# A change to a kernel

A Trainium2 kernel in Tile for eight cores. Each change is traced through the code before it is run; then its result is given, and at the end why.

## The inputs

From the reference program:

~~~python
D_MODEL = 1024
BATCH = 1
SEQ = 512
DEPTH = 2
GRID_W = 64
GLA_HEADS = 4
GLA_DK = 64
GLA_DV = 128
GLA_RANK = 16
GLA_TAU = 16.0
GLA_CHUNK = 64
NA_HEADS = 8
NA_DH = 64
WIN_H = 8
WIN_W = 16
Q_BLOCK_W = 16
K_BLOCK_W = 32
N_EXPERTS = 32
N_GROUPS = 4
EXPERTS_PER_GROUP = N_EXPERTS // N_GROUPS
TOP_K = 2
D_EXPERT = 512
MOE_BLOCK = 128
GLA_QK_W = GLA_HEADS * GLA_DK
GLA_V_W = GLA_HEADS * GLA_DV
NA_W = NA_HEADS * NA_DH
MIX_W = GLA_V_W + NA_W
IN_W = 2 * GLA_QK_W + 2 * GLA_V_W + 2 * GLA_RANK + 3 * NA_W
EPS = 1e-6
NEG = -1e30
kernel_name = "hybrid_gla_natten_grouped_moe_encoder"
_drawn_inputs = setup_float32
def setup_float32(seed: int = 0) -> dict:
    key = jax.random.key(0)
    ks = jax.random.split(key, 20)
    nrm = lambda k, s: jax.random.normal(k, s, jnp.float32)
    D = D_MODEL
    return {
        "x": nrm(ks[0], (BATCH, SEQ, D)),
        "c": nrm(ks[1], (BATCH, D)),
        "w_ada": nrm(ks[2], (DEPTH, D, 6 * D)) * (0.5 * D ** -0.5),
        "b_ada": nrm(ks[3], (DEPTH, 6 * D)) * 0.02,
        "attn_norm": 1.0 + 0.05 * nrm(ks[4], (DEPTH, D)),
        "ffn_norm": 1.0 + 0.05 * nrm(ks[5], (DEPTH, D)),
        "w_in": nrm(ks[6], (DEPTH, D, IN_W)) * D ** -0.5,
        "gla_gate_w": nrm(ks[7], (DEPTH, 2, GLA_RANK, GLA_QK_W)) * GLA_RANK ** -0.5,
        "gla_gate_b": 0.1 * nrm(ks[8], (DEPTH, 2, GLA_QK_W)),
        "gla_out_norm": 1.0 + 0.05 * nrm(ks[9], (DEPTH, GLA_DV)),
        "na_q_norm": 1.0 + 0.05 * nrm(ks[10], (DEPTH, NA_DH)),
        "na_k_norm": 1.0 + 0.05 * nrm(ks[11], (DEPTH, NA_DH)),
        "na_rpb": 0.02 * nrm(ks[12], (DEPTH, NA_HEADS, 2 * WIN_H - 1, 2 * WIN_W - 1)),
        "w_out": nrm(ks[13], (DEPTH, MIX_W, D)) * MIX_W ** -0.5,
        "router_w": nrm(ks[14], (D, N_EXPERTS)) * D ** -0.5,
        "router_b": 0.01 * nrm(ks[15], (N_EXPERTS,)),
        "w1": nrm(ks[16], (DEPTH, N_EXPERTS, D, D_EXPERT)) * D ** -0.5,
        "w3": nrm(ks[17], (DEPTH, N_EXPERTS, D, D_EXPERT)) * D ** -0.5,
        "w2": nrm(ks[18], (DEPTH, N_EXPERTS, D_EXPERT, D)) * D_EXPERT ** -0.5,
    }
def setup_float32(seed=0):
    import zlib
    import numpy as np
    out = dict(_drawn_inputs(seed))
    spreads = {}
    factors = {'na_q_norm': 8.0, 'na_k_norm': 4.388, 'na_rpb': 8.0}
    for name, (base, spread) in spreads.items():
        noise = np.random.default_rng([zlib.crc32(name.encode()), seed]).standard_normal(out[name].shape)
        drawn = base * np.exp(spread * noise) if base else spread * noise
        out[name] = __import__('jax').numpy.asarray(drawn.astype(out[name].dtype))
    for name, factor in factors.items():
        out[name] = (out[name] * factor).astype(out[name].dtype)
    return out
def setup_inputs():
    return {k: jnp.asarray(v).astype(jnp.bfloat16) for k, v in setup_float32(0).items()}
~~~

## The kernel

This version passes the check below. Parts that the changes do not touch are left out, as marked.

~~~python
import numpy as np
import ml_dtypes
import concourse.bass as bass
from concourse import mybir
F32 = mybir.dt.float32
BF = mybir.dt.bfloat16
U16 = mybir.dt.uint16
FP = mybir.dt.float16
ACTF = mybir.ActivationFunctionType
ALU = mybir.AluOpType
AX = mybir.AxisListType
RG = [list(range(8))]
C = 64
I32 = mybir.dt.int32
EPS = 1e-6
NEG = -1e30
BLK = [0, 8, 24, 32]
def input_shard_spec():
    eight = ("core_a", "core_b", "hbm")
    return {
        "gla_gate_w": (None, None, None, ("core_a", "core_b")),
        "gla_gate_b": (None, None, ("core_a", "core_b")),
        "na_rpb": (None, eight, None, None),
        "w1": (None, eight, None, None),
        "w3": (None, eight, None, None),
        "w2": (None, eight, None, None),
    }
def _consts():
# ... lines 29 to 56 left out
    for k, v in cols.items():
        v = np.asarray(v, np.float32)
        off[k] = (o, o + v.shape[1])
        o += v.shape[1]
        arrs.append(v)
    nam = np.asarray(cols_nam, np.float32).astype(ml_dtypes.bfloat16)
    return np.concatenate(arrs, 1).astype(ml_dtypes.bfloat16), off, nam
DUMP = None
def kernel(tc, ins, outs):
# ... lines 66 to 70 left out
    with st:
        EN = mybir.EngineType
# ... lines 73 to 78 left out
        def T(shape, dt=F32, tag=None, bufs=None, name=None):
            return sb.tile(list(shape), dt, tag=tag or name, name=name or tag, bufs=bufs)
        def PS(name="b", dt=F32):
            return ps.tile([128, 512 if dt == F32 else 1024], dt, tag="b", name=name)
        def dump(nm, ap):
            if DUMP is not None and nm in DUMP:
                dd = nc.dram_tensor("d_" + nm, list(ap.shape), ap.dtype)
                sp.dma_start(out=dd[tuple(slice(None) for _ in ap.shape)], in_=ap)
        def mm(out, lhsT, rhs, start, stop, **kw):
            return pe.matmul(out, lhsT, rhs, start=start, stop=stop, skip_group_check=True, **kw)
        wmz = T([128, 128], BF, name="wmz")
        dve.memset(wmz[:], 0.0)
        wps = pw.tile([128, 512], F32, name="wps")
        def warm(n):
            for _ in range(n):
                mm(wps[:].rearrange("p (a c) -> p a c", a=4), wmz[:], wmz[:].unsqueeze(1).to_broadcast([128, 4, 128]), True, True)
# ... lines 95 to 100 left out
        for nm, v in (("ones", 1.0), ("bones", 1.0), ("bd64", 1.0 / 64)):
            b_ = T([128, 128], BF, name="c" + nm)
            if nm == "ones":
                pool.memset(b_[:], v)
            else:
                pool.memset(b_[:], 0.0)
                for h in range(2):
                    pool.memset(b_[64 * h:64 * h + 64, 64 * h:64 * h + 64], v)
            built[nm] = b_[:]
        def CC(k):
            if k in built:
                return built[k]
            return cst[:, coff[k][0]:coff[k][1]]
        ident, ones = CC("ident"), CC("ones")
        def gate(dma, on):
            tc.add_manual_dep(dma.ins, on.ins.name, mybir.DependencyInfo(mybir.DependencyClass.Sync, mybir.DependencyReason.DATA), reason="load order")
        pend, hist, win = [], [], [0]
        def ld(out, in_):
            d = sp.dma_start(out=out, in_=in_)
            while pend:
                gate(d, pend.pop())
            if win[0]:
                if len(hist) >= win[0]:
                    gate(d, hist[-win[0]])
                hist.append(d)
            return d
        def after(inst):
            pend[:] = [inst]
        zt = T([16, 64], BF, name="zt")
        pool.memset(zt[:], 0.0)
        rpb = [nc.dram_tensor(f"rpbpad{l}", [16, 64], BF) for l in range(2)]
        xtok = T([128, 4, 1024], BF, tag="g8", bufs=4, name="xtok")
        def load_wada(l, part):
            n, off = ((256, 0), (512, 2048))[part]
            w = T([128, 8, n], BF, tag=f"wada{part}")
            src = ins["w_ada"][l].rearrange("(p k) c -> p k c", p=128)
            for h in range(2 + 2 * part):
                q = 4 - 2 * part
                ld(w[:, q * h:q * h + q], src[:, q * h:q * h + q, bass.ds(pid * n + off, n)])
            return w
        def load_fm1(l, w):
            src = ins["w_in"][l].rearrange("(k p) c -> p k c", p=128)
            w["fm"] = T([128, 8, 3, 128], BF, tag="wfm")
            ld(w["fm"][:, :, 1, 0:64], src[:, :, bass.ds(pid * 64 + 1568, 64)])
            ld(w["fm"][:, :, 1, 64:128], src[:, :, bass.ds(pid * 64 + 2080, 64)])
# ... lines 146 to 158 left out
        def load_gw(l, w):
            ld(w["gw"][0:16, 0:64], ins["gla_gate_w"][l, 0])
            ld(w["gw"][16:32, 64:128], ins["gla_gate_w"][l, 1])
            ld(w["gb"][:], ins["gla_gate_b"][l].rearrange("a b -> (a b)").unsqueeze(0))
        def load_win_b(l, w, between=lambda: None):
            src = ins["w_in"][l].rearrange("(k p) c -> p k c", p=128)
            hg = (pid // 2) * 64
            if "fm" not in w:
                load_fm1(l, w)
            ld(w["zv"][:, :, 128:192], src[:, :, bass.ds(pid * 64 + 512, 64)])
            ld(w["zv"][:, :, 192:256], src[:, :, bass.ds(hg + 256, 64)])
            between()
            ld(w["fm"][:, :, 0, 0:64], src[:, :, bass.ds(hg, 64)])
            ld(w["fm"][:, :, 2, 0:64], src[:, :, bass.ds(pid * 64 + 1024, 64)])
            ld(w["fm"][:, :, 2, 64:128], src[:, :, bass.ds(pid * 64 + 2592, 64)])
        def dup_win(w):
            pool.tensor_copy(w["fm"][:, :, 0, 64:128], w["zv"][:, :, 192:256])
        def load_wout(l):
            big = T([128, 4, 4, 1024], BF, tag="w2b", name="wout")
            w = big[:, 0:2].rearrange("p a k c -> p (a k) c")
            for h in range(2):
                src = ins["w_out"][l, h * 512:(h + 1) * 512].rearrange("(s p) c -> p s c", p=64)
                for g in range(4):
                    ld(w[h * 64:h * 64 + 64, 2 * g:2 * g + 2], src[:, 2 * g:2 * g + 2])
            return w
        def load_mats(l, ws, *which, hs=(0, 4)):
            for e, i in which:
                nm = ("w1", "w3", "w2")[i]
                n = (8, 8, 4)[i]
                if nm not in ws:
                    ws[nm] = T([128, 4, n, 4096 // n], BF, tag=nm + "b", name=nm)
                src = ins[nm][l, e].rearrange("(k p) c -> p k c", p=128)
                for h in range(*hs):
                    q = n // 4
                    ld(ws[nm][:, e, q * h:q * h + q], src[:, q * h:q * h + q])
        def ldx(t, eng):
            eng.dma_start(out=xtok[:, t], in_=ins["x"][0].rearrange("(t p) f -> p t f", p=128)[:, t])
# ... lines 196 to 211 left out
        for l in range(2):
            pool.dma_start(out=rpb[l][:, :], in_=zt[:])
        class Exch:
            def __init__(self, outs_, n):
                self.st = ExitStack()
                self.cc = self.st.enter_context(tc.collective(replica_groups=RG, shared_outs=outs_, sems=n))
                self.i, self.q = 0, []
            def send(self, out, in_, **kw):
                sem = self.cc.sems[self.i]
                self.i += 1
                inc = self.cc.remote_dma_broadcast_einops(out, in_, remote_sem=sem, **kw)
                self.q.append((sem, inc, out))
                return len(self.q) - 1
            def wait(self, j):
                sem, inc, out = self.q[j]
                self.cc.wait_inc(sem, inc, acquire=[out])
            def close(self):
                self.st.close()
        dum = T([1, 8], F32, name="dum")
        def tick():
            return pool.memset(dum[:], 0.0)
        mda = T([128, 8, 2], F32, tag="mod0", bufs=2)
        ex0 = Exch([mda[:]], 1)
        idh = T([128, 128], FP, name="idh")
        pool.tensor_copy(idh[:], ident)
        Sc = T([128, 4, 64], BF, name="Sc")
        pool.memset(Sc[:], 0.0)
        PT = T([128, 4, 512], BF, name="PT")
        y4 = T([128, 512], BF, name="y4")
        pool.memset(PT[64:128, 2], 0.0)
        pool.memset(PT[0:64, 3], 0.0)
        send = T([128, 8, 128], BF, name="send")
        pool.memset(send[:], 0.0)
        for l in range(2):
            pool.dma_start(out=rpb[l][0:15, 16:47], in_=ins["na_rpb"][l, 0])
# ... lines 247 to 249 left out
        def sq_act(t, lo, hi, c):
            junk = T([128, 1024], BF, tag="f2", bufs=8, name="junk")
            act.activation(junk[:, lo:hi], xtok[:, t, lo:hi], ACTF.Square, accum_out=ss4[:, c:c + 1])
        def sq_dve(t, lo, hi, c):
            junk = T([128, 1024], BF, tag="f2", bufs=8, name="junk")
            dve.scalar_tensor_tensor(junk[:, lo:hi], xtok[:, t, lo:hi], 1.0, xtok[:, t, lo:hi], ALU.mult, ALU.mult, accum_out=ss4[:, c:c + 1])
# ... lines 256 to 259 left out
        def xnorm(t):
            return dve.tensor_scalar(xn[:, t], xtok[:, t], rs4[:, t:t + 1], None, ALU.mult)
# ... lines 262 to 267 left out
        def mod_mv(l, w, part, cp=dve.tensor_copy):
            n = (2, 4)[part]
            mp = PS("mp")
            for k in range(8):
                for j in range(n):
                    mm(mp[:, j:j + 1], w[:, k, j * 128:(j + 1) * 128], cact[:, k:k + 1], k == 0 and j == 0, k == 7)
            ms = T([128, n], F32, tag=f"modsend{part}", bufs=2)
            return ms, cp(ms[:], mp[:, 0:n])
        def mod_half(mp, w, k0, k1):
            for k in range(k0, k1):
                for j in range(4):
                    mm(mp[:, j:j + 1], w[:, k, j * 128:(j + 1) * 128], cact[:, k:k + 1], k == 0 and j == 0, k == 7)
        MODP = dict(repeat="R p j -> S p R j")
        def mod_post(l, part, mod):
            n = (2, 4)[part]
            mv = mod[:].rearrange("p r j -> p (r j)")
            o = 48 * l + 16 * part
            dve.tensor_tensor(mv, mv, bcol[:, o:o + 8 * n], ALU.add)
            return mv
        def mod_a(l, mod):
            mv = mod_post(l, 0, mod)
            s1 = T([128, 8], F32, tag="s1", bufs=2)
            dve.scalar_tensor_tensor(s1[:], mv[:, 8:16], 1.0, vcol[:, 8 * l:8 * l + 8], ALU.add, ALU.mult)
            return dict(sh1=mv[:, 0:8], s1=s1)
        def mod_b(l, mod, d):
            mv = mod_post(l, 1, mod)
            d.update(g1=mv[:, 0:8], sh2=mv[:, 8:16], sc2=mv[:, 16:24], g2=mv[:, 24:32])
        def mod_c(l, d):
            s2 = T([128, 8], F32, tag="s2", bufs=2)
            dve.scalar_tensor_tensor(s2[:], d["sc2"], 1.0, vcol[:, 16 + 8 * l:24 + 8 * l], ALU.add, ALU.mult)
            wr = T([128, 8, 32], F32, tag="wr", bufs=1)
            pool.tensor_tensor(wr[:], rw32[:], s2[:].unsqueeze(2).to_broadcast([128, 8, 32]), ALU.mult)
            cp = PS("cp")
            for k in range(8):
                mm(cp[0:64, 0:32], d["sh2"][:, k:k + 1].to_broadcast([128, 64]), rw32[:, k, :], k == 0, k == 7)
            cvec = T([64, 32], F32, tag="cvec", bufs=2)
            dve.tensor_copy(cvec[:], cp[0:64, 0:32])
            d["s2"], d["wr"], d["cvec"] = s2, wr, cvec
        def prep_wz_a(w, mid=lambda: None):
            tp = PS("tp", BF)
            for k in range(8):
                pe.transpose(tp[0:32, k * 128:(k + 1) * 128], w["lf"][:, k, :], ident)
            mid()
            lt = T([32, 8, 128], BF, tag="f2", bufs=8, name="lt")
            act.copy(lt[:], tp[0:32, :].rearrange("p (k c) -> p k c", k=8))
            return lt
        def prep_wz_b(w, lt):
            zps = []
            for h in range(2):
                zp = PS("zp")
                for k in range(4):
                    mm(zp[:, k * 128:(k + 1) * 128], lt[:, 4 * h + k, :], w["gw"][:], True, True)
                zps.append(zp)
            return zps
        def prep_wz_c(w, zps, engs):
            for h in range(2):
                engs[h](w["zv"][:, 4 * h:4 * h + 4, 0:128], zps[h][:].rearrange("p (k c) -> p k c", k=4))
        hpt = [PS("hp", FP) for _ in range(4)]
        hps = [hpt[k // 2][:, (k % 2) * 512:(k % 2) * 512 + 512] for k in range(8)]
        def hp_t(t):
            for k in range(8):
                pe.transpose(hps[k][:, t * 128:t * 128 + 128], xn[:, t, k * 128:(k + 1) * 128], idh[:])
# ... lines 330 to 341 left out
        hp_t(1)
        msa, ia = mod_mv(0, wada0, 0, act.copy)
        ex0.send(mda[:], msa[:], **MODP)
        ex0.wait(0)
        ex0.close()
        pe.transpose(vp[:, 64:160], brow[:], ident[0:96, 0:96])
        pe.transpose(vp[:, 0:16], vrow[:], ident[0:16, 0:16])
        act.copy(vcol[:, 0:16], vp[:, 0:16])
        act.copy(bcol[:], vp[:, 64:160])
        lt0 = prep_wz_a(win0)
        hp_t(2)
# ... lines 353 to 358 left out
        def f_mid():
            ld(vrow2[16:18, 0:64], ins["na_q_norm"][:, :])
            ld(vrow2[16:18, 64:128], ins["na_k_norm"][:, :])
            ld(cst[:, 128:], cdram[:, 128:])
            ld(nam[:], namd[:, :])
        load_win_b(0, win0, f_mid)
        biasT = []
        for l in range(2):
            bt = T([128, 8, 64], BF, tag="h1", bufs=10, name="biasT")
            for b in range(2):
                base = rpb[l][0:1, 8 * b:8 * b + 1]
                src = bass.AP(base.tensor, base.offset, [[64, 8], [1, 8], [1, 512]])
                pool.dma_start(out=bt[64 * b:64 * b + 64].rearrange("p a c -> p (a c)"), in_=src)
            biasT.append(bt)
        ld(vrow2[0:16], ins["ffn_norm"][:, :].rearrange("l (k p) -> (l k) p", p=128))
        for h in range(2):
# ... lines 375 to 387 left out
        for k in range(8):
            if k in (0, 1, 7):
                act.activation(hT[:, k, :], hps[k], ACTF.Identity, bias=mod0["sh1"][:, k:k + 1], scale=mod0["s1"][:, k:k + 1])
            else:
                dve.tensor_scalar(hT[:, k, :], hps[k], mod0["s1"][:, k:k + 1], mod0["sh1"][:, k:k + 1], ALU.mult, ALU.add)
        prep_wz_c(win0, zps0, (act.copy, dve.tensor_copy))
        dup_win(win0)
        rw32 = T([128, 8, 32], F32, name="rw32")
# ... lines 396 to 406 left out
        def gap0():
            mod_b(0, md[0], mod0)
            xp = PS("xp", BF)
            for k in range(8):
                pe.transpose(xp[:, k * 64:(k + 1) * 64], xo_tok[:, k * 128:(k + 1) * 128], ident[0:64, 0:64])
            act.copy(xT0[:], xp[:, 0:512].rearrange("p (k t) -> p k t", k=8))
            rbp = PS("rbp")
            mm(rbp[0:64, 0:32], ones[0:1, 0:64], rbrow[:], True, True)
            dve.tensor_copy(rbb[:], rbp[0:64, 0:32])
            warm(2)
            mod_c(0, mod0)
            warm(2)
        def gap1():
            warm(4)
            mod_b(1, md[1], mod1)
            mod_c(1, mod1)
            warm(3)
        def mixer(l, hT, w, bt, gap, hook, hook2):
            def fm(i, mid_=lambda: None, mid2=lambda: None):
                o = PS("fm")
                for k in ((0, 2, 1, 3, 4, 5, 7, 6) if l == 0 and i == 1 else range(8)):
                    rhs = hT[:, k, :]
                    if i >= 1:
                        rhs = rhs.rearrange("p (r b c) -> p b r c", r=8, b=8)
                    if k == 4:
                        mid_()
                    if k == 6 and i == 2:
                        mid2()
                    mm(o[:], w["fm"][:, k, i, :], rhs, k == 0, k == (6 if l == 0 and i == 1 else 7))
                return o
            nap = fm(1)
# ... lines 438 to 448 left out
            def zvt(t):
                o = zv[t // 2][:, (t % 2) * 256:(t % 2) * 256 + 256]
                for k in range(8):
                    mm(o, hT[:, k, t * 128:(t + 1) * 128], w["zv"][:, k, :], k == 0, False)
                mm(o[:, 0:128], ones[0:1, 0:128], w["gb"][:], False, True)
# ... lines 454 to 466 left out
            act.activation(zah(0), zh[0], ACTF.Abs)
            act.copy(vk[:, 0:2], vh[0])
            zvt(2)
            zvt(3)
            nmax = T([128, 4], F32, tag="nmax")
            nsum = T([128, 4], F32, tag="nsum")
            P = T([128, 4, 256], FP, tag="f2", bufs=8, name="Pna")
            nas = []
            for h in range(2):
                sp_ = PS("nas")
                nas.append(sp_)
                for j in range(2):
                    n = 2 * h + j
# ... lines 480 to 483 left out
            def pmax(h):
                dve.tensor_reduce(nmax[:, 2 * h:2 * h + 2], nas[h][:].rearrange("p (j k) -> p j k", j=2), AX.X, ALU.max, negate=True)
            def pexp(h):
                for j in range(2):
                    n = 2 * h + j
                    act.activation(P[:, n], nas[h][:, j * 256:(j + 1) * 256], ACTF.Exp, bias=nmax[:, n:n + 1], accum_out=nsum[:, n:n + 1])
            def pnorm(h):
                dve.reciprocal(nsum[:, 2 * h:2 * h + 2], nsum[:, 2 * h:2 * h + 2])
                for n in (2 * h, 2 * h + 1):
                    dve.tensor_scalar(P[:, n], P[:, n], nsum[:, n:n + 1], None, ALU.mult)
# ... lines 494 to 499 left out
            pexp(0)
            act.copy(vk[:, 2:4], vh[1])
            pmax(1)
            pexp(1)
# ... lines 504 to 534 left out
            recv = T([128, 8, 128], BF, tag="f2", bufs=8, name="recv")
            ex = Exch([recv[:], modb[:]], 2)
            up = PS("up")
            upv = up[:, 0:256].rearrange("p (s c) -> p s c", s=4)
            def ups():
                for c in range(4):
                    mm(upv[0:64, c, :], kh[:, c, 0, :], vk[:, c, 0, :], True, True)
                    mm(upv[64:128, 3 - c, :], kh[:, c, 1, :], vk[:, c, 0, :], True, True)
            ptp = PS("ptp", FP)
            def ptps():
                for i in range(8):
                    pe.transpose(ptp[:, i * 128:(i + 1) * 128], P[:, i // 2, 128 * (i % 2):128 * (i % 2) + 128], idh[:])
            ggp = fm(2, ups, ptps)
            U = T([128, 3, 64], F32, tag="U")
            act.copy(U[:], upv[:, 0:3, :])
            ut = T([128, 64], F32, tag="ut")
            for s_ in (1, 2):
# ... lines 552 to 556 left out
            vT = T([128, 512], FP, tag="h1", bufs=10, name="vT")
            act.copy(vT[64:128, :], ggp[64:128, :])
            ge = T([64, 512], F32, tag="f2", bufs=8, name="ge")
            sfp = PS("sfp")
# ... lines 561 to 566 left out
            sT = T([128, 4, 128], BF, tag="h1", bufs=10, name="sT")
            act.copy(sT[:], sfp[:].rearrange("p (c i) -> p c i", c=4))
            act.activation(ge[:], ggp[0:64, :], ACTF.Exp, scale=-1.0)
            for c in range(4):
# ... lines 571 to 577 left out
            PT = T([128, 8, 128], FP, tag="f2", bufs=8, name="PTna")
# ... lines 579 to 584 left out
            dve.tensor_copy(msb[:], mp_[:, 0:4])
            ex.send(modb[:], msb[:], **MODP)
            on = PS("on")
            og = PS("og")
# ... lines 589 to 595 left out
            onv = on[64:128, :].rearrange("p (b r c) -> p b r c", b=8, r=8)
            sdv = send[64:128, :, 0:64].rearrange("p r (b c) -> p b r c", b=8)
            act.copy(send[0:64, :, 0:64], og[0:64, :].rearrange("p (r t) -> p r t", r=8))
            act.copy(sdv[:, 0:4], onv[:, 0:4])
            dve.tensor_tensor(send[0:64, :, 64:128].rearrange("p r (b c) -> p b r c", b=8), ggp[0:64, :].rearrange("p (b r c) -> p b r c", b=8, r=8),
                              ge[:].rearrange("p (b r c) -> p b r c", b=8, r=8), ALU.mult)
            dve.tensor_copy(sdv[:, 4:8], onv[:, 4:8])
            ex.send(recv[:], send[:], rearrange="R p S f -> S p R f")
            hook2(tick())
            ex.wait(0)
            ex.wait(1)
            ex.close()
            md[l] = modb
            gap()
# ... lines 610 to 642 left out
        def ssum(sq, tok):
# ... lines 644 to 649 left out
            r = T([128, 65], F32, tag="rsd")
            n = 65 if tok else 64
            if tok:
                act.activation(r[:, 0:64], p[:, 0:64], ACTF.Ln, scale=1.0 / 1024, bias=EPS)
                act.activation(r[0:64, 64:65], p[0:64, 64:65], ACTF.Ln, scale=1.0 / 1024, bias=EPS)
                act.activation(r[0:64, 64:65], r[0:64, 64:65], ACTF.Exp, scale=-0.5)
                act.activation(r[:, 0:64], r[:, 0:64], ACTF.Exp, scale=-0.5)
            else:
                rsqrt(nc, act, r[:, 0:64], p[:, 0:64], 1.0 / 1024, EPS)
            return r
        def moe(l, x1, sq1, mod, ws, last, hook, mida, midb, mide, late, lasth):
# ... lines 661 to 663 left out
            h2a = T([128, 8, 512], FP, tag="g8", bufs=4, name="h2all")
            ex = Exch([Gr[:], h2a[:]], 3)
            p, p2 = PS("ssq"), PS("ssq2")
            for h in range(2):
# ... lines 668 to 686 left out
            act.activation(lg[:], lg[:], ACTF.Exp, scale=-1.0)
            tp = PS("tkp", FP)
            for k in range(8):
                h, j = k // 4, k % 4
                pe.transpose(tp[64 * h:64 * h + 64, j * 128:(j + 1) * 128], h2[:, k, :], idh[:])
            ht = T([128, 512], FP, tag="h1", bufs=10, name="htok")
            act.copy(ht[:], tp[:, 0:512])
            g4 = lambda ap: ap.rearrange("p (g e) -> p g e", g=4)
            dve.tensor_scalar(lg[:], lg[:], 1.0, None, ALU.add)
# ... lines 696 to 711 left out
            G = T([128, 32], BF, tag="G")
# ... lines 713 to 715 left out
            dump(f"G{l}", G[:])
            ex.send(Gr[:], G[:], rearrange="R p (S e) -> S p R e")
            ex.send(h2a[:, :, 0:256], ht[:, 0:256], repeat="R p f -> S p R f")
            ex.send(h2a[:, :, 256:512], ht[:, 256:512], repeat="R p f -> S p R f")
            i_g = tick()
            ex.wait(0)
            ex.wait(1)
            ex.wait(2)
            ex.close()
            mida()
            msk = T([128, 32], BF, tag="msk")
# ... lines 727 to 738 left out
            P = T([128, 8, 4, C], BF, tag="g8", bufs=4, name="P")
            iov = CC("iota").rearrange("p (c b) -> p c b", b=2).unsqueeze(1)
            def onehot(q):
                pq = P[:, 2 * q:2 * q + 2].rearrange("p r e (c b) -> p (r e) c b", b=2)
                dve.tensor_tensor(pq, iov[:, :, 0:C // 2].to_broadcast([128, 8, C // 2, 2]),
                                  r1[:, 8 * q:8 * q + 8, :].unsqueeze(2).to_broadcast([128, 8, C // 2, 2]), ALU.is_equal)
# ... lines 745 to 772 left out
            PG = T([64, 32, C], BF, tag="g8", bufs=4, name="PG")
            PG4 = T([64, 8, C], BF, tag="h1", bufs=10, name="PG4")
            pool.tensor_tensor(PG[:], P[0:64].rearrange("p r e c -> p (r e) c"),
                               Gr[0:64].rearrange("p r e -> p (r e)").unsqueeze(2).to_broadcast([64, 32, C]), ALU.mult)
            pool.tensor_tensor(g4e[:], Gr[0:64], hot[0:64].unsqueeze(1).to_broadcast([64, 8, 4]), ALU.mult)
            def ptrans():
                tp = PS("ptt", BF)
                for R in range(8):
                    pe.transpose(tp[:, R * 64:R * 64 + 64], PG[:, 4 * R:4 * R + 2, :].rearrange("p e c -> p (e c)"), ident[0:64, 0:64])
                dve.tensor_copy(PT[:, 0], tp[:, 0:512])
                tp = PS("ptt", BF)
                for R in range(8):
                    pe.transpose(tp[0:64, R * 64:R * 64 + 64], PG[:, 4 * R + 2, :], ident[0:64, 0:64])
                for h, cp in ((0, act.copy), (1, dve.tensor_copy)):
                    cp(PT[64 * h:64 * h + 64, 2 + h], tp[0:64, 0:512])
            def ptrans4():
                tp = PS("ptt", BF)
                for R in range(8):
                    pe.transpose(tp[0:64, R * 64:R * 64 + 64], PG4[:, R, :], ident[0:64, 0:64])
                    pe.transpose(tp[64:128, R * 64:R * 64 + 64], PG[:, 4 * R + 3, :], ident[0:64, 0:64])
                act.copy(PT[:, 1], tp[:, 0:512])
            def ada(eng, out, k, in_):
                s_, b_ = mod["s2"][:, k:k + 1], mod["sh2"][:, k:k + 1]
                if eng is act:
                    act.activation(out[:, k], in_, ACTF.Identity, bias=b_, scale=s_)
                else:
                    dve.tensor_scalar(out[:, k], in_, s_, b_, ALU.mult, ALU.add)
            XT = T([128, 8, 4 * C], FP, tag="g8", bufs=4, name="XT")
            for g in range(2):
                A, B = PS("gA"), PS("gB")
                for R in range(8):
                    for i in range(2):
                        j = 2 * g + i
                        for bk, h in ((A, slice(0, 64)), (B, slice(64, 128))):
                            mm(bk[:, 256 * i:256 * i + 256], h2a[h, R, j * 128:(j + 1) * 128], P[h, R].rearrange("p e c -> p (e c)"), R == 0 and i == 0, R == 7)
                for i in range(2):
                    ada(act, XT, 2 * g + i, A[:, 256 * i:256 * i + 256])
                    ada(dve, XT, 2 * g + i + 4, B[:, 256 * i:256 * i + 256])
            dve.tensor_reduce(g4[:], g4e[:], AX.X, ALU.add)
            pool.tensor_tensor(PG4[:], P4[0:64], g4[:].unsqueeze(2).to_broadcast([64, 8, C]), ALU.mult)
            XT4 = T([128, 8, C], FP, tag="h1", bufs=10, name="XT4")
            A, B = PS("gA"), PS("gB")
            for j in range(4):
                for R in range(8):
                    mm(A[:, C * j:C * j + C], h2a[0:64, R, j * 128:(j + 1) * 128], P4[0:64, R], R == 0, R == 7)
                    mm(B[:, C * j:C * j + C], h2a[64:128, R, j * 128:(j + 1) * 128], P4[64:128, R], R == 0, R == 7)
            for j in range(4):
                ada(act, XT4, j, A[:, C * j:C * j + C])
                ada(dve, XT4, j + 4, B[:, C * j:C * j + C])
            def silu(h1, h3, n, p, sg=None, hm=None):
                if sg is None:
                    sg = T([128, 512], F32, tag="f2", bufs=8, name="sg")
                    hm = T([128, 512], BF, tag="h1", bufs=10, name="hm")
                sv = sg[0:p, 0:n]
                act.activation(sv, h1, ACTF.Exp, scale=-1.0)
                act.activation(sv, sv, ACTF.Ln, bias=1.0)
                act.activation(sv, sv, ACTF.Exp, scale=-1.0)
                dve.tensor_tensor(sv, sv, h1, ALU.mult)
                dve.tensor_tensor(hm[0:p, 0:n], sv, h3, ALU.mult)
                return hm
            def extra_passes(OV, w1, w3, w2):
                b1, b2 = PS("xa"), PS("xb")
                tp = PS("xt", FP)
                tq = PS("xq", BF)
                Px = T([128, 8, C], BF, tag="h1", bufs=10, name="Px")
                PGx = T([64, 8, C], BF, tag="h1", bufs=10, name="PGx")
                Xx = T([128, 8, C], FP, tag="h1", bufs=10, name="Xx")
                PTx = T([64, 512], BF, tag="h1", bufs=10, name="PTx")
                hm = T([128, 512], BF, tag="f2", bufs=8, name="hmx")
                hTx = T([128, 4, C], BF, tag="f2", bufs=8, name="hTx")
                X = T([64, 1024], FP, tag="f2", bufs=8, name="X")
                yx = T([64, 1024], BF, tag="f2", bufs=8, name="yx")
                sg = T([128, 512], F32, tag="f2", bufs=8, name="sgx")
                rem = T([128, 4], F32, tag="rem")
                bas = T([128, 4], F32, tag="bas")
                oh = T([128, 4], F32, tag="oh")
                rmx = T([128, 2], F32, tag="rmx")
                itr = T([128, 28], F32, tag="itr")
                num = T([128, 2], I32, tag="num")
                rsl = T([128, 8], F32, tag="rsl")
                rse = T([128, 8, 4], F32, tag="rse")
                gsl = T([64, 8], F32, tag="gsl")
                rv = r1[:, :, 0].rearrange("p (r e) -> p r e", e=4)
                b8 = lambda t, n: t[0:n].unsqueeze(1).to_broadcast([n, 8, 4])
                one = lambda ap: ap.rearrange("p a c -> p (a c)")
                dve.tensor_scalar(rem[:], ovr[:], -C - 0.5, None, ALU.add)
                dve.tensor_scalar(bas[:], hot[:], float(C), float(C), ALU.mult, ALU.add)
                dve.tensor_tensor(itr[:].rearrange("p (e j) -> p e j", e=4), rem[:].unsqueeze(2).to_broadcast([128, 4, 7]),
                                  CC("thr").unsqueeze(1).to_broadcast([128, 4, 7]), ALU.is_gt)
                dve.tensor_reduce(rmx[:, 0:1], itr[:], AX.X, ALU.add)
                dve.tensor_copy(num[:, 0:1], rmx[:, 0:1])
                n_it = nc.values_load(num[0:1, 0:1], min_val=0, max_val=28)
                with tc.For_i(0, n_it, 1):
                    dve.tensor_reduce(rmx[:, 0:1], rem[:], AX.X, ALU.max)
                    dve.tensor_scalar(oh[:], rem[:], rmx[:, 0:1], None, ALU.is_ge)
                    dve.scalar_tensor_tensor(itr[:, 0:4], oh[:], 1.0, CC("i04"), ALU.mult, ALU.mult, accum_out=rmx[:, 1:2])
                    dve.tensor_copy(num[:, 1:2], rmx[:, 1:2])
                    dve.tensor_tensor(rse[:], rv, b8(bas, 128), ALU.subtract)
                    dve.tensor_tensor(rse[:], rse[:], b8(oh, 128), ALU.mult)
                    dve.tensor_reduce(rsl[:], rse[:], AX.X, ALU.add)
                    dve.tensor_tensor(rse[0:64], Gr[0:64], b8(oh, 64), ALU.mult)
                    dve.tensor_reduce(gsl[:], rse[0:64], AX.X, ALU.add)
                    dve.scalar_tensor_tensor(rem[:], oh[:], -float(C), rem[:], ALU.mult, ALU.add)
                    dve.scalar_tensor_tensor(bas[:], oh[:], float(C), bas[:], ALU.mult, ALU.add)
                    dve.tensor_tensor(Px[:], CC("iota")[:, 0:C].unsqueeze(1).to_broadcast([128, 8, C]),
                                      rsl[:].unsqueeze(2).to_broadcast([128, 8, C]), ALU.is_equal)
                    dve.tensor_tensor(PGx[:], Px[0:64], gsl[:].unsqueeze(2).to_broadcast([64, 8, C]), ALU.mult)
                    e = nc.values_load(num[0:1, 1:2], engines=(mybir.EngineType.PE,), min_val=0, max_val=3)
                    for h, b in ((0, b1), (1, b2)):
                        for R in range(8):
                            mm(b[0:64, :], Px[64 * h:64 * h + 64, R, :], h2a[64 * h:64 * h + 64, R, :], R == 0, R == 7)
                        act.copy(X[:, 512 * h:512 * h + 512], b[0:64, :])
                    for k in range(8):
                        pe.transpose(tp[:, C * k:C * k + C], X[:, 128 * k:128 * k + 128], idh[0:64, 0:64])
                    for k in range(8):
                        ada(act, Xx, k, tp[:, C * k:C * k + C])
                    for R in range(8):
                        pe.transpose(tq[0:64, R * 64:R * 64 + 64], PGx[:, R, :], ident[0:64, 0:64])
                    act.copy(PTx[:], tq[0:64, 0:512])
                    for w, b in ((w1, b1), (w3, b2)):
                        for k in range(8):
                            mm(b[0:64, :], Xx[:, k, :], one(w[:, bass.ds(e, 1), k, :]), k == 0, k == 7)
                    silu(b1[0:64, :], b2[0:64, :], 512, 64, sg, hm)
                    for m in range(4):
                        pe.transpose(tq[:, C * m:C * m + C], hm[0:64, m * 128:(m + 1) * 128], ident[0:64, 0:64])
                    act.copy(hTx[:], tq[:, 0:4 * C].rearrange("p (m c) -> p m c", m=4))
                    for nh, b in ((0, b1), (1, b2)):
                        for m in range(4):
                            mm(b[0:64, :], hTx[:, m, :], one(w2[:, bass.ds(e, 1), m, nh * 512:(nh + 1) * 512]), m == 0, m == 3)
                        act.copy(yx[:, nh * 512:(nh + 1) * 512], b[0:64, :])
                    for k in range(8):
                        b = (b1, b2)[k % 2]
                        mm(b[:], yx[:, k * 128:(k + 1) * 128], PTx[:], True, True)
                        dve.scalar_tensor_tensor(OV[:, k, :], b[:], mod["g2"][:, k:k + 1], OV[:, k, :], ALU.mult, ALU.add)
            hms = [None] * 4
            w1, w3, w2 = ws["w1"], ws["w3"], ws["w2"]
            hv = nc.values_load(hii[0:1, 0:1], engines=(mybir.EngineType.PE,), min_val=0, max_val=3)
            def g1(e):
                h1, h3 = PS("h1"), PS("h3")
                for w, h in ((w1, h1), (w3, h3)):
                    for m in range(4):
                        for k in range(8):
                            mm(h[:, m * C:(m + 1) * C], w[:, e, k, m * 128:(m + 1) * 128], XT[:, k, e * C:(e + 1) * C], k == 0, k == 7)
                hms[e] = silu(h1[:, 0:4 * C], h3[:, 0:4 * C], 4 * C, 128)
            def g1x():
                h1, h3 = PS("h1"), PS("h3")
                for w, h in ((w1, h1), (w3, h3)):
                    for k in range(8):
                        mm(h[0:64, :], XT4[:, k, :], w[:, bass.ds(hv, 1), k, :].rearrange("p a c -> p (a c)"), k == 0, k == 7)
                        mm(h[64:128, :], XT[:, k, 3 * C:4 * C], w[:, 3, k, :], k == 0, k == 7)
                return silu(h1[:], h3[:], 512, 128)
            def trx(hm4):
                tp = PS("hmt", BF)
                for m in range(4):
                    pe.transpose(tp[:, 128 * m:128 * m + 128], hm4[:, m * 128:(m + 1) * 128], ident)
                hT4 = T([128, 4, 2 * C], BF, tag="h1", bufs=10, name="hT4")
                dve.tensor_copy(hT4[:], tp[:, 0:512].rearrange("p (m c) -> p m c", m=4))
                return hT4
            cbs = {}
            def comb(k, es):
                if k not in cbs:
                    cbs[k] = PS("cb")
                for e in es:
                    if e < 2:
                        mm(cbs[k][:], y[:, e, k * 128:(k + 1) * 128], PT[:, e, :], e == 0, e == 1)
                    else:
                        mm(cbs[k][:], y4[:, (k % 4) * 128:(k % 4) * 128 + 128], PT[:, 2 + k // 4, :], False, False)
            def ycopy(p, yps):
                for nh, yp in enumerate(yps):
                    (act.copy if nh == 0 or p else dve.tensor_copy)(y[:, p, nh * 512:(nh + 1) * 512], yp[:])
            def g2a():
                yps = [PS("yp"), PS("yp")]
                for m in range(4):
                    for nh in range(2):
                        for i in range(2):
                            mm(yps[nh][64 * i:64 * i + 64, :], hms[i][:, m * C:(m + 1) * C], w2[:, i, m, nh * 512:(nh + 1) * 512], m == 0, m == 3)
                ycopy(0, yps)
            def g2c():
                yp = PS("yp")
                for m in range(4):
                    for nh in range(2):
                        mm(yp[64 * nh:64 * nh + 64, :], hms[2][:, m * C:(m + 1) * C], w2[:, 2, m, nh * 512:(nh + 1) * 512], m == 0, m == 3)
                act.copy(y4[:], yp[:])
            def g2b(hT4):
                yps = [PS("yp"), PS("yp")]
                for nh in range(2):
                    for m in range(4):
                        mm(yps[nh][0:64, :], hT4[:, m, 0:C], w2[:, bass.ds(hv, 1), m, nh * 512:(nh + 1) * 512].rearrange("p a c -> p (a c)"), m == 0, m == 3)
                        mm(yps[nh][64:128, :], hT4[:, m, C:2 * C], w2[:, 3, m, nh * 512:(nh + 1) * 512], m == 0, m == 3)
                ycopy(1, yps)
            for e in range(3):
                g1(e)
            hm4 = g1x()
            OV = T([128, 8, 512], BF, tag="g8", bufs=4, name="OV")
            pool.memset(OV[:], 0.0)
            nov = nc.values_load(hii[0:1, 1:2], min_val=0, max_val=512)
            with tc.If(nov > C, preferred_fallthrough_block=False):
                extra_passes(OV, w1, w3, w2)
            YRt = T([128, 4, 8, 512], BF, tag="w1b", name="YRt")
            YR = YRt[:, 0].rearrange("p a c -> p (a c)")
            fin = [YRt[0:64, 1 + i // 2].rearrange("p a c -> p (a c)")[:, 2048 * (i % 2):2048 * (i % 2) + 2048].rearrange("p (r f) -> p r f", r=8) for i in range(4)]
            if last:
                ex = Exch([YR] + fin, 8)
            else:
                nx = {"hT": T([128, 8, 512], FP, tag="g8", bufs=4, name="hT"), "mda": T([128, 8, 2], F32, tag="mod0", bufs=2)}
                ex = nx["ex"] = Exch([YR, nx["hT"][:], nx["mda"][:]], 6)
            y = T([128, 2, 1024], BF, tag="g8", bufs=4, name="y")
            g2a()
            hT4 = trx(hm4)
            g2c()
            ptrans()
            ptrans4()
            for k in range(4):
                comb(k, [0, 2])
            g2b(hT4)
            x2 = T([128, 8, 64], BF if last else F32, tag="h1" if last else "xT", bufs=10 if last else 2, name="x2")
            sq2 = None if last else T([128, 8, 64], BF, tag="h1", bufs=10, name="sqo")
            Ys = T([128, 4096], BF, tag="g8", bufs=4, name="Ys")
            PCS = ((0, 2), (2, 4), (4, 6), (6, 8)) if last else ((0, 4), (4, 6), (6, 8))
            YV = lambda t, a, b, nm: t[:, a * 512:b * 512].rearrange(f"p ({nm} f) -> p {nm} f", **{nm: 8})
            ids = []
            for a, b in PCS:
                reg = Ys[:, a * 512:b * 512].rearrange("p (s k t) -> p s k t", s=8, t=64)
                for k in range(a, b):
                    comb(k, [1] if k < 4 else [0, 2, 1])
                    st = lambda ap: ap.rearrange("p (s t) -> p s t", s=8)
                    if k in ((2, 4) if last else (1, 4)):
                        ya = T([128, 512], BF, tag="h1", bufs=10, name="ya")
                        act.activation(ya[:], cbs[k][:], ACTF.Copy, scale=mod["g2"][:, k:k + 1])
                        pool.tensor_tensor(reg[:, :, k - a, :], st(ya[:]), st(OV[:, k, :]), ALU.add)
                    else:
                        dve.scalar_tensor_tensor(reg[:, :, k - a, :], st(cbs[k][:]), mod["g2"][:, k:k + 1], st(OV[:, k, :]), ALU.mult, ALU.add)
                ids.append(ex.send(YV(YR, a, b, "r"), YV(Ys, a, b, "s"), rearrange="R p S f -> S p R f"))
            late()
            if not last:
                ia = ex.send(nx["mda"][:], md["msa"][:], **MODP)
            lasth()
            if not last:
                ex.wait(ia)
            for j in ids:
                ex.wait(j)
            def ysum(a, b):
                hs = slice(a, b)
                yp = PS("ysum")
                n = (b - a) * 64
                for R in range(8):
                    mm(yp[:, 0:n], ident, YR[:, a * 512 + R * n:a * 512 + R * n + n], R == 0, R == 7)
                dve.tensor_tensor(x2[:, hs], yp[:, 0:n].rearrange("p (m t) -> p m t", t=64), x1[:, hs], ALU.add)
            if not last:
                u1 = nx["u1"] = T([128, 8, 64], F32, tag="f2", bufs=8, name="u1")
                for i, (a, b) in enumerate(PCS):
                    ysum(a, b)
                    act.activation(sq2[:, a:b], x2[:, a:b], ACTF.Square)
                    if i == 1:
                        mod1.update(mod_a(1, nx["mda"]))
                for i, (a, b) in enumerate(PCS):
                    (pool, pool, dve)[i].tensor_tensor(u1[:, a:b], x2[:, a:b], mod1["s1"][:, a:b].unsqueeze(2).to_broadcast([128, b - a, 64]), ALU.mult)
            else:
                ids = []
                def emit(i):
                    a, b = PCS[i]
                    tp = PS("xop", BF)
                    for k in range(2):
                        pe.transpose(tp[0:64, k * 128:(k + 1) * 128], x2[:, a + k, :], ident)
                    xo = T([64, 512], BF, tag="h1", bufs=10, name="xo")
                    act.copy(xo[:, 0:256], tp[0:64, 0:256])
                    if i >= 2:
                        ex.wait(ids[i - 2])
                    ids.append(ex.send(fin[i], xo[:, 0:256], repeat="R p f -> S p R f"))
                for i, (a, b) in enumerate(PCS):
                    ysum(a, b)
                    if i:
                        emit(i - 1)
                emit(3)
                for i, (a, b) in enumerate(PCS):
                    if i >= 2:
                        ex.wait(ids[i])
                    sp.dma_start(out=outs[0][0].rearrange("(r t) f -> t r f", r=8)[:, :, a * 128:b * 128], in_=fin[i])
                ex.close()
            return x2, sq2, None if last else nx
        st1 = {}
        def hk0(i_):
            pass
        def hk1(i_):
            after(i_)
            load_mats(0, moe0, (0, 1), hs=(3, 4))
            load_mats(0, moe0, (1, 0), (1, 1), (2, 0))
            load_mats(0, moe0, (2, 1), hs=(0, 1))
        def hk2(i_):
            after(i_)
            load_mats(0, moe0, (2, 1), hs=(1, 4))
            load_mats(0, moe0, (3, 0), (3, 1), (0, 2), (1, 2), (2, 2), (3, 2))
            st1["wada"] = load_wada(1, 0)
            win1.update(load_win_a(1))
            load_win_b(1, win1)
            load_gw(1, win1)
        def mida0():
            warm(9)
        def midb0():
            warm(2)
        def mide0():
            pass
        def late1():
            md["msa"], _ = mod_mv(1, st1["wada"], 0)
        def lasth0():
            after(tick())
            wadab.append(load_wada(1, 1))
        mod1 = {}
        moe1 = {}
        recv = mixer(0, hT, win0, biasT[0], gap0, hk0, hk1)
        x1, sq1 = attn_out(0, recv, xT0, mod0, wout0)
        dump("x1", x1[:])
        x2, sq2, nx = moe(0, x1, sq1, mod0, moe0, False, hk2, mida0, midb0, mide0, late1, lasth0)
        dump("x2", x2[:])
        u1 = nx["u1"]
        r = ssum(sq2, False)
        ho = T([128, 8, 64], FP, tag="h1", bufs=10, name="h2own")
        bck = lambda ap, a, b: ap[:, a:b].unsqueeze(2).to_broadcast([128, b - a, 64])
        bcr = lambda a, b: r[:, 0:64].unsqueeze(1).to_broadcast([128, b - a, 64])
        for eng, a, b in ((dve, 0, 4), (pool, 5, 8), (dve, 4, 5)):
            eng.tensor_tensor(u1[:, a:b], u1[:, a:b], bcr(a, b), ALU.mult)
            eng.tensor_tensor(ho[:, a:b], u1[:, a:b], bck(mod1["sh1"], a, b), ALU.add)
        lt1 = prep_wz_a(win1)
        warm(5)
        prep_wz_c(win1, prep_wz_b(win1, lt1), (act.copy, act.copy))
        warm(5)
        hT1, ex = nx["hT"], nx["ex"]
        hv = hT1[:].rearrange("p k (r t) -> p k r t", r=8)
        ids = [ex.send(hv[:, 4 * h:4 * h + 4], ho[:, 4 * h:4 * h + 4], repeat="R p k t -> S p k R t") for h in range(2)]
        after(tick())
        st1["wout"] = load_wout(1)
        load_mats(1, moe1, (0, 0), (0, 1), (1, 0))
        for j in ids:
            ex.wait(j)
        ex.close()
        dup_win(win1)
        def hk4(i_):
            after(i_)
            load_mats(1, moe1, (1, 1), (2, 0), (2, 1))
        def hk5(i_):
            after(i_)
            load_mats(1, moe1, (3, 0), (3, 1), (0, 2), (1, 2), (2, 2), (3, 2))
        recv = mixer(1, hT1, win1, biasT[1], gap1, hk0, hk4)
        x3, sq3 = attn_out(1, recv, x2, mod1, st1["wout"])
        dump("x3", x3[:])
        moe(1, x3, sq3, mod1, moe1, True, hk5, lambda: warm(7), lambda: warm(2), lambda: None, lambda: None, lambda: None)
def rsqrt(nc, act, out, in_, scale, eps):
    act.activation(out, in_, ACTF.Ln, scale=scale, bias=eps)
    act.activation(out, out, ACTF.Exp, scale=-0.5)
~~~

## The check

Each version is built for the chip and then run in the instruction-level simulator with its race detector on. The run must end, and the outputs must be finite and agree with the reference within bounds. A version can fail by a data race, a semaphore race, a deadlock, NaN or inf, wrong values, a read of memory that it has not written, or a refusal by the build. The simulator fills memory that was never written with NaN and refuses most reads of bytes that still belong to an earlier tile. Tile gives a tile its slot at its first write; tiles of one tag take their slots in the order in which the code first writes them, while other ready work may be reordered; a deadlock over slots is found when the kernel is built.

## Change 1, to the kernel above

~~~diff
--- before.py
+++ after.py
@@ -970,9 +970,11 @@
                 extra_passes(OV, w1, w3, w2)
             YRt = T([128, 4, 8, 512], BF, tag="w1b", name="YRt")
             YR = YRt[:, 0].rearrange("p a c -> p (a c)")
-            fin = [YRt[0:64, 1 + i // 2].rearrange("p a c -> p (a c)")[:, 2048 * (i % 2):2048 * (i % 2) + 2048].rearrange("p (r f) -> p r f", r=8) for i in range(4)]
+            PCS = ((0, 2), (2, 4), (4, 6), (6, 7), (7, 8)) if last else ((0, 4), (4, 6), (6, 8))
+            fl = YRt[0:64, 1:3].rearrange("p a b c -> p (a b c)")
+            fin = [fl[:, a * 1024:b * 1024].rearrange("p (r f) -> p r f", r=8) for a, b in PCS]
             if last:
-                ex = Exch([YR] + fin, 8)
+                ex = Exch([YR] + fin, 10)
             else:
                 nx = {"hT": T([128, 8, 512], FP, tag="g8", bufs=4, name="hT"), "mda": T([128, 8, 2], F32, tag="mod0", bufs=2)}
                 ex = nx["ex"] = Exch([YR, nx["hT"][:], nx["mda"][:]], 6)
@@ -988,7 +990,6 @@
             x2 = T([128, 8, 64], BF if last else F32, tag="h1" if last else "xT", bufs=10 if last else 2, name="x2")
             sq2 = None if last else T([128, 8, 64], BF, tag="h1", bufs=10, name="sqo")
             Ys = T([128, 4096], BF, tag="g8", bufs=4, name="Ys")
-            PCS = ((0, 2), (2, 4), (4, 6), (6, 8)) if last else ((0, 4), (4, 6), (6, 8))
             YV = lambda t, a, b, nm: t[:, a * 512:b * 512].rearrange(f"p ({nm} f) -> p {nm} f", **{nm: 8})
             ids = []
             for a, b in PCS:
@@ -996,7 +997,7 @@
                 for k in range(a, b):
                     comb(k, [1] if k < 4 else [0, 2, 1])
                     st = lambda ap: ap.rearrange("p (s t) -> p s t", s=8)
-                    if k in ((2, 4) if last else (1, 4)):
+                    if k in ((2,) if last else (1, 4)):
                         ya = T([128, 512], BF, tag="h1", bufs=10, name="ya")
                         act.activation(ya[:], cbs[k][:], ACTF.Copy, scale=mod["g2"][:, k:k + 1])
                         pool.tensor_tensor(reg[:, :, k - a, :], st(ya[:]), st(OV[:, k, :]), ALU.add)
@@ -1032,20 +1033,20 @@
                 def emit(i):
                     a, b = PCS[i]
                     tp = PS("xop", BF)
-                    for k in range(2):
+                    for k in range(b - a):
                         pe.transpose(tp[0:64, k * 128:(k + 1) * 128], x2[:, a + k, :], ident)
                     xo = T([64, 512], BF, tag="h1", bufs=10, name="xo")
-                    act.copy(xo[:, 0:256], tp[0:64, 0:256])
+                    act.copy(xo[:, 0:128 * (b - a)], tp[0:64, 0:128 * (b - a)])
                     if i >= 2:
                         ex.wait(ids[i - 2])
-                    ids.append(ex.send(fin[i], xo[:, 0:256], repeat="R p f -> S p R f"))
+                    ids.append(ex.send(fin[i], xo[:, 0:128 * (b - a)], repeat="R p f -> S p R f"))
                 for i, (a, b) in enumerate(PCS):
                     ysum(a, b)
                     if i:
                         emit(i - 1)
-                emit(3)
+                emit(len(PCS) - 1)
                 for i, (a, b) in enumerate(PCS):
-                    if i >= 2:
+                    if i >= len(PCS) - 2:
                         ex.wait(ids[i])
                     sp.dma_start(out=outs[0][0].rearrange("(r t) f -> t r f", r=8)[:, :, a * 128:b * 128], in_=fin[i])
                 ex.close()
~~~

### Trace

1. The diff, hunk by hunk.
 - `PCS` moves above `fin`. For `last` it becomes five pieces (0,2),(2,4),(4,6),(6,7),(7,8); for layer 0 it stays three.
 - `fl` views `YRt[0:64, 1:3]` flat, and `fin` is cut from it by `a * 1024:b * 1024`. Memory: tag `w1b`, partitions 0 to 63.
 - `Exch([YR] + fin, 8)` becomes 10 semaphores.
 - The old `PCS` line is removed.
 - Last layer: `k in (2, 4)` becomes `k in (2,)`, so k=4 leaves the ACT and Pool path (`ya`, tag `h1`) for the DVE path.
 - `emit` loops over `b - a` transposes and copies and sends `128 * (b - a)` columns (PSUM tag `b`, tag `h1`).
 - `emit(3)` becomes `emit(len(PCS) - 1)`, and the closing waits apply for `i >= len(PCS) - 2`.

2. Is `PCS` bound before every use? `fin` uses it two lines after the new definition. The loop over pieces, `emit`, and the final loops come later in the same function. Nothing rebinds it. The comprehension `for a, b in PCS` has its own scope. Closed.

3. Does `fl` stay within the tile? `YRt` is [128, 4, 8, 512]. The slice 1:3 gives [64, 2, 8, 512], contiguous per partition, so `fl` is [64, 8192].
 Last layer: pieces are 0:2048, 2048:4096, 4096:6144, 6144:7168, 7168:8192. Widths 2048 and 1024 divide by r=8 into f=256 and f=128. The last ends exactly at 8192. They are disjoint from each other, and from `YR`, which is `YRt[:, 0]`.
 Layer 0: slices 0:4096, 4096:6144, 6144:8192 also divide by 8; they are views that are never written. Legal, and unused.

4. Does each Y piece go where it is read? For (6,7), `reg = Ys[:, 3072:3584]` is viewed with s=8, t=64, hence k=1, shape [128, 8, 1, 64]. The write uses `k - a` = 0. For (7,8) it is `Ys[:, 3584:4096]`, again `k - a` = 0. All eight s blocks of 64 are written before the send, so no unwritten byte is sent.
 `YV(Ys, 6, 7, "s")` is [128, 8, 64] and `YV(YR, 6, 7, "r")` is [128, 8, 64], matching `"R p S f -> S p R f"`. The 128-byte runs are still contiguous; the `G` send in this same function has runs of four bf16.
 The read: `ysum(6, 7)` has n = 64 and reads `YR[:, 3072 + R * 64 : +64]` for R=0..7, ending at 3584. That is the received layout, R major with f=64. `ysum(7, 8)` reads 3584:4096. For (2,4), n=128 and 1024 + R*128 ends at 2048, as sent. Every read byte has a sender.

5. Could writing `reg` of (7,8) race with the send of (6,7)? The former touches `Ys` columns 3584 to 4095, the latter reads 3072 to 3583. They share no byte. The same holds for the receiving side in `YR`. Closed.

6. Semaphore use. `Exch.send` takes `self.cc.sems[self.i]` and increments `i`. The Y loop sends five: indices 0..4. `late()` and `lasth()` in the last layer are `lambda: None`, and the mda send is only for `not last`. `emit` runs for i=0 (after `ysum` 1), 1, 2, 3 and finally 4: five sends, indices 5..9. Ten sends on ten semaphores: none is out of range, none is shared by two sends. Eight would have been exceeded; the constant was raised to match.

7. Waits. The first `ids` holds 0..4 and `for j in ids: ex.wait(j)` waits all of them before `ysum`. Then `ids = []`.
 `emit(2)` waits `ids[0]`, `emit(3)` waits `ids[1]`, `emit(4)` waits `ids[2]`. In the closing loop `i >= 3` waits `ids[3]` and `ids[4]`. Each of the five `fin` regions is waited exactly once. Had the bound stayed at 2, `ids[2]` would be waited twice; it did not. The output DMA of `fin[0..2]` follows waits already issued with `acquire=[out]`; those of `fin[3]` and `fin[4]` follow their own. No output DMA lacks an acquire.
 Can cores block one another? `emit(i)` waits for piece i-2, which each core sends before it reaches that wait. Progress by induction on i: no cycle.

8. `emit` shapes. i=3: (6,7), one transpose of `x2[:, 6, :]` ([128, 64]) into `tp[0:64, 0:128]`; the copy reads exactly 0:128 and writes `xo[:, 0:128]`; the send reads exactly that. `fin[3]` is [64, 8, 128], matching `"R p f -> S p R f"` with f=128. i=0: two transposes fill 0:256, f=256, `fin[0]` [64, 8, 256]. i=4 reads `x2[:, 7, :]`, written by `ysum(7, 8)`, which precedes `emit(4)`. When `emit(3)` runs, `ysum` of piece 3 has been written.
 Output: `[:, :, 768:896]` and `[:, :, 896:1024]` are [64, 8, 128], matching. The five ranges tile 0:1024.

9. k=4 on DVE. `dve.scalar_tensor_tensor(reg[:, :, 0, :], st(cbs[4][:]), g2, st(OV[:, 4, :]), mult, add)`: one tensor from PSUM, one from SBUF, output bf16 in SBUF. The Trainium skill's PSUM page allows VectorE at most one tensor input from PSUM, which holds. The pointer scalar does not count. Numerically it drops one bf16 rounding. The bank of `cbs[4]` has one reader, after `comb(4, [0, 2, 1])`. The accumulation flags are not changed.

10. Slots. Tag `h1` (10 slots): one `ya` fewer and one `xo` more. At the tail live tiles are `x2` and at most five `xo`, even if none were released before `ex.close()`: six of ten. The earlier ones (`hms`, `hT4`, `PG4`, `XT4`) have their last readers before `ysum`. `xo` keeps its [64, 512] size.
 PSUM tag `b`: one more `ysum` and one more `xop` tile, each evacuated by one copy or add with no later dependence on a newer bank. A cycle would need an evacuation to wait on a newer PSUM tile. The only wait between is the Exch wait before a send, and the `act.copy` that frees `xop` comes before it. The slot count of `ps` is in omitted lines, but demand at once does not grow.

11. Descriptors. Two extra sends exist: one of 128 partitions by 8 blocks, one of 64 by 8. The hang notes warn of too many descriptors for the Pool carveout. Each send has no more runs than before; only the number of sends grows, and the waits in `emit` keep later ones paced. How the collective's builder accounts for ring space is not visible, a small residual.

12. Weighing. No fault was found. The riskiest new access is the output DMA of `fin[2]`, whose wait moved out of the closing loop; it is closed by `ex.wait(ids[i - 2])` at i=4. Second is the semaphore count, closed by `ex = Exch([YR] + fin, 10)`. The forecast is that the version passes, with residual doubt on the unseen builder's limits.

Verdict before the run: it passes the check (chance of passing: 91 in 100).

### Result

The version passed the check.

## Why change 1 passed

A near version deadlocked:

~~~text
concourse.bass_interp.DeadlockException: Deadlock detected!
 Core 0 deadlocked waiting for Sem97 (barrier_Pool_Activation_PE_DVE_SP_release), sem=0 is_ge 1 in instruction I-6357
 Core 0 deadlocked waiting for Sem97 (barrier_Pool_Activation_PE_DVE_SP_release), sem=0 is_ge 1 in instruction I-6355
~~~

From that version to this one:

~~~diff
--- before.py
+++ after.py
@@ -1047,5 +1047,5 @@
                 emit(len(PCS) - 1)
                 for i, (a, b) in enumerate(PCS):
-                    if i >= 2:
+                    if i >= len(PCS) - 2:
                         ex.wait(ids[i])
                     sp.dma_start(out=outs[0][0].rearrange("(r t) f -> t r f", r=8)[:, :, a * 128:b * 128], in_=fin[i])
~~~

The easiest place to break was the closing wait list. Five pieces give five final sends, and `emit` declares `ex.wait(ids[i - 2])` for i = 2, 3, 4, that is `ids[0]`, `ids[1]`, `ids[2]`. The closing loop must add only `ids[3]` and `ids[4]`. `if i >= len(PCS) - 2:` does that, so each send's count is announced once.

The near version kept `if i >= 2:`, right for four pieces, where `emit` covered only `ids[0]` and `ids[1]`. With five, `ids[2]` is announced twice: its semaphore is expected to gain twice `inc`, while that one send, made by all eight cores, supplies one `inc`. By the settled facts, `wait_inc` only declares the count, but the later output DMA reading `fin[2]` waits for the total, and the kernel end waits for every announced count. That total never arrives. The message names only `barrier_Pool_Activation_PE_DVE_SP_release` at 0; likely SP, or whichever engine waits for the missing count, never reaches the barrier and the others stay there. The rule is from the settled facts, the double announcement from the code. The ten semaphores in `Exch([YR] + fin, 10)` match five Y sends and five final sends.

The trace in hindsight. The forecast was right; step 7 decided it, noting that a bound left at 2 would wait for `ids[2]` twice, though it did not name the deadlock. False in step 7: "before it reaches that wait". `wait_inc` executes nothing by default and holds no engine; it binds later accesses to `fin[i - 2]` and the kernel end. Step 10 repeats this: "The only wait between is the Exch wait before a send"; no executed wait stands there. Step 11: "the waits in `emit` keep later ones paced"; they pace no send. Step 10's PSUM claim rested on the left-out `ps` pool, and step 11's ring doubt on the unseen builder. The pass settles both for the build and simulator only; descriptor space on the chip is not run.

To carry over. When a change alters the number of pieces in a send loop with lagged `wait_inc` calls, list which sends the loop and its closing part announce, and check that each is announced exactly once.
